# A change to a kernel

A Trainium2 kernel in Tile for eight cores. Each change is traced through the code before it is run; then its result is given, and at the end why.

## The inputs

From the reference program:

~~~python
D_MODEL = 2048
BATCH = 1
SEQ = 256
DEPTH = 1
CHUNK = 64
D_MIX = D_MODEL
D_A = D_MIX // 2
D_B = D_MIX - D_A
GROUP_DIM = 64
N_GROUPS_A = D_A // GROUP_DIM
N_GROUPS_B = D_B // GROUP_DIM
CONV_A_WIDTH = 3
CONV_B_WIDTH = 31
D_IN = 3 * D_A + 2 * D_B
D_FF = 4 * D_MODEL
EPS = 1e-6
HEAD_DIM = 128
H_A = 4
H_B = 6
H_C = 6
N_HEADS = H_A + H_B + H_C
H_SOFT = H_B + H_C
MIX_WIDTH = N_HEADS * HEAD_DIM
N_BRANCH = 3
D_FF_2 = -(-(8 * D_MODEL) // (3 * 256)) * 256
Q_BLOCK = 128
MOBA_BLOCK = 256
MOBA_TOPK = 3
MOBA_Q_CHUNK = 32
DILATIONS = ((128, 1), (512, 4), (2048, 16))
BAND_BLOCK = 128
N_BUCKETS = 32
MAX_DISTANCE = 2048
RMS_EPS = 1e-6
NEG_INF = -1e30
_drawn_inputs = setup_float32
def setup_float32(seed=0):
    out = dict(first_inputs(seed))
    for name, value in second_inputs(seed + 1).items():
        if name != "x":
            out[name + "_2"] = value
    return out
def setup_float32(seed=0):
    import zlib
    import numpy as np
    out = dict(_drawn_inputs(seed))
    spreads = {}
    factors = {'ln_b_gain': 5.358,
     'ln_b_bias': 6.458,
     'mix_post_gain': 3.519,
     'mlp_pre_gain': 4.043,
     'mlp_post_gain': 4.452,
     'g_mix_2': 8.0,
     'q_gain_2': 8.0,
     'k_gain_2': 8.0,
     'g_ffn_2': 6.31}
    for name, (base, spread) in spreads.items():
        noise = np.random.default_rng([zlib.crc32(name.encode()), seed]).standard_normal(out[name].shape)
        drawn = base * np.exp(spread * noise) if base else spread * noise
        out[name] = __import__('jax').numpy.asarray(drawn.astype(out[name].dtype))
    for name, factor in factors.items():
        out[name] = (out[name] * factor).astype(out[name].dtype)
    return out
def setup_inputs():
    return {k: jnp.asarray(v).astype(jnp.bfloat16) for k, v in setup_float32(0).items()}
~~~

## The kernel

This version passes the check below. Parts that the changes do not touch are left out, as marked.

~~~python
import math
import ml_dtypes
import numpy as np
import concourse.bass as bass
from concourse import mybir
AF = mybir.ActivationFunctionType
OP = mybir.AluOpType
BF = mybir.dt.bfloat16
F32 = mybir.dt.float32
HF = mybir.dt.float16
AX = mybir.AxisListType
ALL8 = [list(range(8))]
EPS = 1e-6
OWN = ("core_a", "core_b", "hbm")
RING = 31
def input_shard_spec():
    return {
        "conv_a_w": (None, None, OWN),
        "conv_b_w": (None, None, OWN),
        "conv_b_bias": (None, OWN),
        "w_out": (None, None, OWN),
        "ln_b_gain": (None, OWN),
# ... lines 23 to 32 left out
def bucket_of(d):
    if d < 16:
        return d
    return min(31, 16 + int(math.log(d / 16.0) / math.log(2048 / 16.0) * 16))
# ... lines 37 to 45 left out
        mult = (1 if d <= 128 else 0) + (1 if d % 4 == 0 else 0) + (1 if d % 16 == 0 else 0)
# ... lines 47 to 52 left out
def kernel(tc, ins, outs):
    nc = tc.nc
    V, S, T, P, SY = nc.vector, nc.scalar, nc.tensor, nc.gpsimd, nc.sync
# ... lines 56 to 64 left out
    def sync_after(inst, dep):
        tc.add_manual_dep(
            inst.ins, dep.ins.name,
            mybir.DependencyInfo(mybir.DependencyClass.Sync, mybir.DependencyReason.DATA),
            reason="paced load",
        )
    from contextlib import ExitStack
    table = {"load": None, "users": []}
    def order_after(inst, dep):
        tc.add_manual_dep(
            inst, dep.name,
            mybir.DependencyInfo(mybir.DependencyClass.NoSync, mybir.DependencyReason.SCHED_ONLY),
            reason="activation table",
        )
    def ACT(**kw):
        a = S.activation(**kw)
        if table["load"] is not None:
            order_after(a.ins, table["load"])
        table["users"].append(a.ins)
        return a
    def act_set(i):
        load = mybir.InstLoadActFuncSet(
            act_func_set_id=i, name=nc.get_next_instruction_name(), engine=mybir.EngineType.Activation,
            ins=[], outs=[])
        S.add_instruction(load)
        for u in table["users"]:
            order_after(load, u)
        table["load"], table["users"] = load, []
    with ExitStack() as es:
        es.enter_context(tc.manual_schedule(engines={
            mybir.EngineType.PE, mybir.EngineType.Activation, mybir.EngineType.SP}))
        cst = es.enter_context(tc.tile_pool(name="cst", bufs=1))
        act = es.enter_context(tc.tile_pool(name="act", bufs=1))
        sm = es.enter_context(tc.tile_pool(name="sm", bufs=2))
        wp = es.enter_context(tc.tile_pool(name="wp", bufs=RING))
        mm = es.enter_context(tc.tile_pool(name="mm", bufs=5, space=bass.MemoryType.PSUM))
        mi = es.enter_context(tc.tile_pool(name="mi", bufs=3, space=bass.MemoryType.PSUM))
        dr = es.enter_context(tc.tile_pool(name="dr", bufs=1, space=bass.MemoryType.DRAM))
        def acc(parts=128, n=256):
            return mm.tile([parts, n], F32, tag="mm", name="mmt")
        def misc(parts=128, n=256, dt=F32):
            return mi.tile([parts, n], dt, tag="mi", name="mit")
        def fs(nm):
            return sm.tile([128, 256], F32, tag="f", name=nm, bufs=10)
        def bs(nm, dt=BF):
            return sm.tile([128, 256], dt, tag="b", name=nm, bufs=8)
        def rsq(o, i, scale=1.0, bias=None, power=-0.5):
            ACT(out=o, in_=i, func=AF.Ln, scale=scale, bias=0.0 if bias is None else bias[:o.shape[0], :])
            return ACT(out=o, in_=o, func=AF.Exp, scale=power)
        def tt(eng, o, a, b, op):
            return eng.tensor_tensor(out=o, in0=a, in1=b, op=op)
        def bc(ap2, n):
            return ap2.unsqueeze(1).to_broadcast([128, n, ap2.shape[-1]])
        def ring(nm, dt=BF):
            return wp.tile([128, 8, 256], dt, tag="w", name=nm)
        def flat(t):
            return t[:].rearrange("p a b -> p (a b)")
        def wload(ap, after=None, w=256, rows=128):
            t = ring("wt")
            d = SY.dma_start(out=t[:rows, :, :w], in_=ap)
            if after is not None:
                sync_after(d, after)
            return t
# ... lines 128 to 130 left out
        identb = cst.tile([128, 128], BF, name="identb")
        S.dma_start(out=identb[:], in_=c_identb[:, :])
        rowsA = sm.tile([64, 128], BF, name="rowsA", bufs=1)
        rowsB = sm.tile([64, 128], BF, name="rowsB", bufs=1)
        v16 = lambda nm, n: ins[nm][0].rearrange("(a p) -> a p", p=128)
        S.dma_start(out=rowsA[0:16, :], in_=v16("mix_pre_gain", 16))
        S.dma_start(out=rowsA[16:47, :], in_=ins["conv_b_w"][0])
        S.dma_start(out=rowsA[47:50, :], in_=ins["conv_a_w"][0])
        identf = cst.tile([128, 128], F32, name="identf")
        P.dma_start(out=identf[:], in_=c_ident[:, :])
        epsc = cst.tile([128, 1], F32, name="epsc")
        V.memset(epsc[:], EPS)
        onesb = cst.tile([128, 128], BF, name="onesb")
        V.memset(onesb[:], 1.0)
        onesf = cst.tile([128, 128], F32, name="onesf")
# ... lines 146 to 163 left out
        rowsC = sm.tile([12, 128], BF, name="rowsC", bufs=1)
        P.dma_start(out=rowsC[:], in_=ins["q_gain_2"][0])
        relb = sm.tile([32, 12], BF, name="relb", bufs=1)
        S.dma_start(out=relb[:], in_=ins["rel_bias_2"][:, :])
        oneh = sm.tile([32, 512], BF, name="oneh", bufs=1)
        S.dma_start(out=oneh[:], in_=c_onehot[:, :])
        addc = sm.tile([12, 512], F32, tag="r5", name="addc", bufs=1)
        S.dma_start(out=addc[:], in_=c_addc[:, :])
        tbs = cst.tile([12, 512], BF, name="tbs")
# ... lines 173 to 175 left out
        wup = [wload(wu_v[n % 2, n // 2]) for n in range(5)]
        wd_v = ins["w_down"][0].rearrange("(r i p) n -> i p r n", i=8, p=128)
        vecT = cst.tile([128, 50], F32, name="vecT")
        vecB = cst.tile([128, 53], F32, name="vecB")
        vecC = cst.tile([128, 12], F32, name="vecC")
        g_pre, cbw, caw = vecT[:, 0:16], vecT[:, 16:47], vecT[:, 47:50]
        cbb, ln_g, ln_b, post1 = vecB[:, 0:1], vecB[:, 1:2], vecB[:, 2:3], vecB[:, 3:5]
        g_mlp, g_mix, post2, gffn, kgain = vecB[:, 5:21], vecB[:, 21:37], vecB[:, 37:39], vecB[:, 39:41], vecB[:, 41:53]
        def vec_transpose(dst, src, n):
            pA = misc(128, n, BF)
            T.transpose(pA[:], src[0:n, :], identb[0:n, 0:n])
            V.tensor_copy(dst[:], pA[:])
        sqj = flat(ring("sqj"))
        xss = sm.tile([128, 2], F32, name="xss")
        xr = sm.tile([128, 2], F32, name="xr")
        xT = act.tile([128, 2, 8, 256], BF, name="xT")
# ... lines 192 to 197 left out
        for a in range(2):
            for q in range(2):
                pt = mi.tile([128, 8, 128], BF, tag="mi", name="ptx")
# ... lines 201 to 211 left out
        Rx = cst.tile([128, 256], F32, tag="R", name="Rx", bufs=2)
        V.tensor_copy(Rx[:], pR[:])
        for k in range(16):
            V.scalar_tensor_tensor(out=uT[k % 2][:, k // 2, :], in0=xT[:, k % 2, k // 2, :], scalar=g_pre[:, k:k + 1],
                                   in1=Rx[:], op0=OP.mult, op1=OP.mult)
        x_own = cst.tile([128, 2, 256], F32, tag="own", name="x_own", bufs=2)
        V.tensor_copy(x_own[:], xT[:, :, bass.ds(pidv, 1), :].rearrange("p i o t -> p i (o t)"))
        dgt = [ring("dgw%d" % i)[:].rearrange("p a (b c) -> p (a b) c", c=128) for i in range(3)]
        dgw = [dgt[j // 16][:, j % 16, :] for j in range(34)]
        for j in range(34):
# ... lines 222 to 229 left out
        gpad = sm.tile([128, 286], HF, name="gpad", bufs=1)
# ... lines 231 to 234 left out
        cvp = sm.tile([128, 258], HF, name="cvp", bufs=1)
# ... lines 236 to 244 left out
        pcb = acc()
# ... lines 246 to 250 left out
        AGP = "R p f -> S p R f"
        AGS = "R p f -> S (R p) f"
        def send(cc, sem, dst, src, **kw):
            inc = cc.remote_dma_broadcast_einops(dst, src, remote_sem=sem, **kw)
            cc.wait_inc(sem, inc, acquire=[dst])
        def stat_row(sqs):
            pr = misc(1, 256)
            for n, s in enumerate(sqs):
                T.matmul(pr[:], lhsT=onesb[:, 0:1], rhs=s, start=n == 0, stop=n == len(sqs) - 1)
            row = sm.tile([1, 256], F32, tag="row", name="row")
            V.tensor_copy(row[:], pr[:])
            return row
        def gain_mul(o, i, g, n):
            if n % 8 in (3, 5, 7):
                V.tensor_scalar(out=o, in0=i, scalar1=g, scalar2=None, op0=OP.mult)
            else:
                ACT(out=o, in_=i, func=AF.Copy, scale=g)
        def sigmoid(x):
            e = fs("sge")
            V.tensor_scalar(out=e[:], in0=x[:], scalar1=-80.0, scalar2=None, op0=OP.max)
            ACT(out=e[:], in_=e[:], func=AF.Exp, scale=-1.0)
            ACT(out=e[:], in_=e[:], func=AF.Ln, bias=1.0)
            ACT(out=e[:], in_=e[:], func=AF.Exp, scale=-1.0)
            return e
        def stat_sum(dst):
            ps = misc()
            T.matmul(ps[:], lhsT=onesf[0:8, :], rhs=dst[:], start=True, stop=True)
            return ps
        def rms_from(ps, nm):
            r = cst.tile([128, 256], F32, tag="R", name=nm, bufs=2)
            rsq(r[:], ps[:], 1.0 / 2048, epsc)
            return r
        yas = bs("yas", HF)
        tt(V, yas[:], pca[:], bR[:], OP.mult)
        gcs = bs("gcs", HF)
        ACT(out=gcs[:], in_=pcb[:], func=AF.Identity, bias=cbb)
        gsq = bs("gsq")
        ACT(out=gsq[:], in_=pcb[:], func=AF.Square, bias=cbb)
        gf = fs("gf")
        ACT(out=gf[:], in_=pcb[:], func=AF.Identity, bias=cbb)
        act_set(6)
        yd = ring("yd", HF)
        ybd = ring("ybd", HF)
        lst = cst.tile([8, 512], F32, name="lst")
        with tc.collective(replica_groups=ALL8, shared_outs=[yd[:], ybd[:], lst[:]], sems=3) as cc:
            prl = misc(1, 512)
            T.matmul(prl[:, 0:256], lhsT=onesb[:, 0:1], rhs=gcs[:], start=True, stop=True)
            T.matmul(prl[:, 256:512], lhsT=onesb[:, 0:1], rhs=gsq[:], start=True, stop=True)
            lrow = sm.tile([1, 512], F32, tag="r5", name="lrow", bufs=1)
            e1a = V.tensor_scalar(out=lrow[:], in0=prl[:], scalar1=1.0 / 1024, scalar2=None, op0=OP.mult)
            send(cc, cc.sems[0], lst[:], lrow[:], repeat=AGS)
            send(cc, cc.sems[1], yd[:], yas[:], repeat=AGP)
            pl = misc(128, 512)
            T.matmul(pl[:], lhsT=onesf[0:8, :], rhs=lst[:], start=True, stop=True)
            lv = fs("lv")
            ACT(out=lv[:], in_=pl[:, 0:256], func=AF.Square)
            lt = fs("lt")
            tt(V, lt[:], gf[:], pl[:, 0:256], OP.subtract)
            tt(V, lv[:], pl[:, 256:512], lv[:], OP.subtract)
            V.tensor_scalar(out=lv[:], in0=lv[:], scalar1=0.0, scalar2=EPS, op0=OP.max, op1=OP.add)
            rsq(lv[:], lv[:])
            tt(V, lt[:], lt[:], lv[:], OP.mult)
            V.tensor_scalar(out=lt[:], in0=lt[:], scalar1=ln_g, scalar2=ln_b, op0=OP.mult, op1=OP.add)
            sl = sigmoid(lt)
            ybs = bs("ybs", HF)
            wup += [wload(wu_v[n % 2, n // 2], after=e1a) for n in range(5, 8)]
            wdn = [wload(wd_v[0], after=e1a)]
            e1b = tt(V, ybs[:], lt[:], sl[:], OP.mult)
            send(cc, cc.sems[2], ybd[:], ybs[:], repeat=AGP)
            wdn += [wload(wd_v[i], after=e1b) for i in (1, 2)]
        def two_piece(wt, rhs, m):
            p = acc()
            for i in range(2):
                for r in range(8):
                    T.matmul(p[:], lhsT=wt[i][:, r, m * 128:(m + 1) * 128], rhs=rhs(i, r),
                             start=(i == 0 and r == 0), stop=(i == 1 and r == 7))
            return p
        od = [ring("od%d" % m, HF) for m in range(2)]
        zd = [ring("zd%d" % i, HF) for i in range(8)]
        ost = cst.tile([8, 256], F32, tag="st", name="ost", bufs=3)
        hst = cst.tile([8, 256], F32, tag="st", name="hst", bufs=3)
        go = sm.tile([128, 2, 256], HF, name="go", bufs=1)
        with tc.collective(replica_groups=ALL8, shared_outs=[od[0][:], od[1][:], ost[:]], sems=3) as cc:
# ... lines 334 to 340 left out
            for m in range(2):
# ... lines 342 to 344 left out
                sqs.append(sq[:])
                e2a = V.tensor_scalar(out=go[:, m, :], in0=p[:], scalar1=post1[:, m:m + 1], scalar2=None, op0=OP.mult)
                if m == 0:
                    send(cc, cc.sems[0], od[0][:], go[:, 0, :], repeat=AGP)
            wdn += [wload(wd_v[i], after=e2a) for i in (3, 4)]
            row = stat_row(sqs)
            send(cc, cc.sems[2], ost[:], row[:], repeat=AGS)
            send(cc, cc.sems[1], od[1][:], go[:, 1, :], repeat=AGP)
            Ro = rms_from(stat_sum(ost), "Ro")
            Ro16 = bs("Ro16", HF)
            V.tensor_copy(Ro16[:], Ro[:])
            hT = act.tile([128, 2, 8, 256], HF, name="hT")
            hg = act.tile([128, 2, 8, 256], HF, tag="hg", name="hg")
            for i in range(2):
                for r in range(0, 8, 2):
                    t = sm.tile([128, 2, 256], HF, tag="ht", name="ht")
# ... lines 361 to 365 left out
            h_own = cst.tile([128, 2, 256], F32, tag="own", name="h_own", bufs=2)
            tt(P, h_own[:], go[:], bc(Ro[:], 2), OP.mult)
            tt(P, h_own[:], h_own[:], x_own[:], OP.add)
            hsq = sm.tile([128, 2, 256], BF, tag="hsq", name="hsq", bufs=1)
            tt(P, hsq[:], h_own[:], h_own[:], OP.mult)
        dtb = dr.tile([12, 32 * 513], BF, name="dtb")
        dtw = SY.dma_start(out=dtb[:, :].rearrange("h (q i) -> h q i", i=513)[:, :, 0:512],
                     in_=tbs[:].unsqueeze(1).to_broadcast([12, 32, 512]))
        sync_after(dtw, e2a)
        bias = [cst.tile([128, 256], BF, name="bias%d" % g) for g in range(4)]
        s0 = bass.ds(255 - pid * 32, 256)
        SY.dma_start(out=bias[0][:], in_=c_stick[:, s0])
# ... lines 378 to 381 left out
        gq16 = cst.tile([128, 16], F32, name="gq16")
        gk16 = cst.tile([128, 16], F32, name="gk16")
        ex16 = cst.tile([128, 16], F32, name="ex16")
# ... lines 385 to 389 left out
        V.tensor_scalar(out=gq16[:, 4:16], in0=vecC[:, 0:12], scalar1=128 ** -0.5, scalar2=None, op0=OP.mult)
        gq = cst.tile([128, 2], F32, name="gq")
        gk = cst.tile([128, 2], F32, name="gk")
        exq = cst.tile([128, 2], F32, name="exq")
# ... lines 394 to 396 left out
        with tc.collective(replica_groups=ALL8, shared_outs=[z[:] for z in zd] + [hst[:]], sems=9) as cc:
            zev = []
            def up_done(p, mt):
                zs = bs("zs", HF)
                rl = fs("rl")
                V.scalar_tensor_tensor(out=rl[:], in0=p[:], scalar=0.0, in1=R2[:], op0=OP.max, op1=OP.mult)
                zev.append(ACT(out=zs[:], in_=rl[:], func=AF.Square))
                if mt in (1, 3, 5):
                    wdn.append(wload(wd_v[5 + mt // 2], after=zev[-1]))
                send(cc, cc.sems[mt], zd[mt][:], zs[:], repeat=AGP)
            for b in range(4):
                ps = [acc() for _ in range(2)]
                if b == 0:
                    order = [(i, r, m) for i in range(2) for r in range(8) for m in range(2)]
                else:
                    order = [(i, r, m) for m in range(2) for i in range(2) for r in range(8)]
                for (i, r, m) in order:
                    T.matmul(ps[m][:], lhsT=wup[2 * b + i][:, r, m * 128:(m + 1) * 128], rhs=hg[:, i, r, :],
                             start=(i == 0 and r == 0), stop=(i == 1 and r == 7))
                    if b == 0 and (i, r, m) == (0, 5, 1):
                        row = stat_row([hsq[:, 0, :], hsq[:, 1, :]])
                        send(cc, cc.sems[8], hst[:], row[:], repeat=AGS)
                    if b == 0 and (i, r, m) == (1, 6, 1):
                        R2 = rms_from(stat_sum(hst), "R2")
                    if i == 1 and r == 7:
                        up_done(ps[m], 2 * b + m)
        w2v = ins["w_in_2"][0].rearrange("(r i p) (s n) -> s i p r n", i=2, p=128, n=2048)
        own = bass.ds(pid * 256, 256)
        wk, wq, wv = [[wload(w2v[s_, i][:, :, own], after=zev[7]) for i in range(2)] for s_ in (1, 0, 2)]
        w2g = ins["w_in_2"][0].rearrange("(r i p) (s n) -> s i p r n", i=2, p=128, n=2048)
        wg = [[wload(w2g[3, i][:, :, own], after=zev[7]) for i in range(2)]]
        fd = [ring("fd%d" % m, HF) for m in range(2)]
        fst = cst.tile([8, 256], F32, tag="st", name="fst", bufs=3)
        hst2 = cst.tile([8, 256], F32, tag="st", name="hst2", bufs=3)
        gz = sm.tile([128, 2, 256], HF, name="gz", bufs=1)
        with tc.collective(replica_groups=ALL8, shared_outs=[fd[0][:], fd[1][:], fst[:]], sems=3) as cc:
            pz = [acc() for _ in range(2)]
            for m, i in [(m, i) for i in range(4) for m in range(2)] + [(m, i) for m in range(2) for i in range(4, 8)]:
                if True:
                    for r in range(8):
                        T.matmul(pz[m][:], lhsT=wdn[i][:, r, m * 128:(m + 1) * 128], rhs=zd[i][:, r, :],
                                 start=(i == 0 and r == 0), stop=(i == 7 and r == 7))
            sqs = []
            for m in range(2):
                sq = bs("sq")
                ACT(out=sq[:], in_=pz[m][:], func=AF.Square)
                sqs.append(sq[:])
                e4a = V.tensor_scalar(out=gz[:, m, :], in0=pz[m][:], scalar1=post2[:, m:m + 1], scalar2=None, op0=OP.mult)
                if m == 0:
                    send(cc, cc.sems[0], fd[0][:], gz[:, 0, :], repeat=AGP)
            row = stat_row(sqs)
            send(cc, cc.sems[2], fst[:], row[:], repeat=AGS)
            send(cc, cc.sems[1], fd[1][:], gz[:, 1, :], repeat=AGP)
            wg += [[wload(w2g[4 + b, i][:, :, own], after=e4a) for i in range(2)] for b in range(2)]
            Rz = rms_from(stat_sum(fst), "Rz")
            Rz16 = bs("Rz16", HF)
            V.tensor_copy(Rz16[:], Rz[:])
            hm = act.tile([128, 2, 8, 256], HF, tag="hg", name="hm")
            for i in range(2):
                for r in range(0, 8, 2):
                    t = sm.tile([128, 2, 256], HF, tag="ht", name="ht")
# ... lines 458 to 462 left out
            h2_own = cst.tile([128, 2, 256], F32, tag="own", name="h2_own", bufs=2)
            tt(P, h2_own[:], gz[:], bc(Rz[:], 2), OP.mult)
            tt(P, h2_own[:], h2_own[:], h_own[:], OP.add)
            hsq2 = sm.tile([128, 2, 256], BF, tag="hsq", name="hsq2", bufs=1)
            tt(P, hsq2[:], h2_own[:], h2_own[:], OP.mult)
        kd = [ring("kd%d" % i, HF) for i in range(2)]
        vd = [ring("vd%d" % i) for i in range(2)]
        qd = cst.tile([128, 8, 2, 32], HF, name="qd")
        ksend = sm.tile([128, 2, 256], HF, name="ksend", bufs=1)
        vsend = sm.tile([128, 2, 256], BF, name="vsend", bufs=1)
        qsend = sm.tile([128, 8, 2, 32], HF, name="qsend", bufs=1)
        with tc.collective(replica_groups=ALL8,
                           shared_outs=[kd[0][:], kd[1][:], vd[0][:], vd[1][:], qd[:], hst2[:]], sems=6) as cc:
            def hmr(i, r):
                return hm[:, i, r, :]
            pk = [acc() for _ in range(4)]
            for i in range(2):
                for r in range(8):
                    for m in range(4):
                        T.matmul(pk[m][:], lhsT=(wk, wq)[m // 2][i][:, r, (m % 2) * 128:(m % 2 + 1) * 128],
                                 rhs=hmr(i, r), start=(i == 0 and r == 0), stop=(i == 1 and r == 7))
                    if (i, r) == (0, 5):
                        row = stat_row([hsq2[:, 0, :], hsq2[:, 1, :]])
                        send(cc, cc.sems[5], hst2[:], row[:], repeat=AGS)
            R3 = rms_from(stat_sum(hst2), "R3")
            pcol = misc(128, 2)
            for a in range(2):
                T.matmul(pcol[:, a:a + 1], lhsT=hst2[:, a * 128:(a + 1) * 128], rhs=onesf[0:8, 0:1],
                         start=True, stop=True)
            r3c = cst.tile([128, 2], F32, name="r3c")
            rsq(r3c[:], pcol[:], 1.0 / 2048, epsc)
            def headnorm(items, view, sends):
                st = []
                for (p, m, gain, dst) in items:
                    a = fs("hn")
                    tt(V, a[:], p[:], R3[:], OP.mult)
                    s = bs("hs")
                    ACT(out=s[:], in_=a[:], func=AF.Square)
                    st.append((a, s))
                rrs = []
                for n, (p, m, gain, dst) in enumerate(items):
                    pss = misc()
                    T.matmul(pss[:], lhsT=onesb[:], rhs=st[n][1][:], start=True, stop=True)
                    rr = fs("hr")
                    ACT(out=rr[:], in_=pss[:], func=AF.Ln, scale=1.0 / 128, bias=epsc[:])
                    rrs.append(rr)
                for n, (p, m, gain, dst) in enumerate(items):
                    rr = rrs[n]
                    ACT(out=rr[:], in_=rr[:], func=AF.Exp, scale=exq[:, m:m + 1])
                    V.scalar_tensor_tensor(out=dst, in0=view(st[n][0][:]), scalar=gain[:, m:m + 1], in1=view(rr[:]),
                                           op0=OP.mult, op1=OP.mult)
                    if sends:
                        sends[n]()
            headnorm([(pk[0], 0, gk, ksend[:, 0, :]), (pk[1], 1, gk, ksend[:, 1, :])], lambda a: a, [
                lambda: send(cc, cc.sems[0], kd[0][:], ksend[:, 0, :], repeat=AGP),
                lambda: send(cc, cc.sems[1], kd[1][:], ksend[:, 1, :], repeat=AGP)])
            headnorm([(pk[2], 0, gq, qsend[:, :, 0, :]), (pk[3], 1, gq, qsend[:, :, 1, :])],
                     lambda a: a.rearrange("p (s q) -> p s q", q=32), [])
            send(cc, cc.sems[4], qd[:], qsend[:], rearrange="R p S h q -> S p R h q")
            for a in range(2):
                pv = acc()
                for i in range(2):
                    for r in range(8):
                        T.matmul(pv[:], lhsT=hm[:, i, r, a * 128:(a + 1) * 128], rhs=wv[i][:, r, :],
                                 start=(i == 0 and r == 0), stop=(i == 1 and r == 7))
                e5 = ACT(out=vsend[:, a, :], in_=pv[:], func=AF.Copy, scale=r3c[:, a:a + 1])
                send(cc, cc.sems[2 + a], vd[a][:], vsend[:, a, :], repeat=AGP)
        wb_v = ins["w_branch_2"][0].rearrange("(i r p) n -> i p r n", p=128, r=8)
        wb = [wload(wb_v[i], after=e5) for i in range(2)]
        wo2_v = ins["w_out_2"][0].rearrange("(r i p) n -> i p r n", i=2, p=128)
        wo2 = [wload(wo2_v[i], after=e5) for i in range(2)]
        gate = [[None, None] for _ in range(3)]
        gin = {}
        def gate_mm(b):
            for m in range(2):
                p = two_piece(wg[b], hmr, m)
                a = fs("ga")
                tt(V, a[:], p[:], R3[:], OP.mult)
                gin[b, m] = a
        def gate_act(b):
            for m in range(2):
                e = sigmoid(gin[b, m])
                g = cst.tile([128, 256], BF, name="gate%d%d" % (b, m))
                V.tensor_copy(g[:], e[:])
                gate[b][m] = g
        aos = [sm.tile([128, 8, 32], BF, name="aos%d" % x, bufs=1) for x in range(2)]
# ... lines 549 to 551 left out
        def att_scores(g):
            ps = misc()
            for j in range(4):
                T.matmul(ps[32 * j:32 * j + 32, :], lhsT=qd[:, 2 * g + j // 2, j % 2, :],
                         rhs=kd[j % 2][:, 2 * g + j // 2, :], start=True, stop=True)
            z = sm.tile([128, 256], F32, tag="az", name="az", bufs=4)
            tt(V, z[:], ps[:], bias[g][:], OP.add)
            zs_[g] = z
        def att_stick():
# ... lines 561 to 570 left out
            tot = sm.tile([128, 1], F32, tag="tot", name="tot")
# ... lines 572 to 577 left out
        def att_soft(g):
            z = zs_[g]
            mx = sm.tile([128, 1], F32, tag="mx", name="mx", bufs=3)
            V.tensor_reduce(out=mx[:], in_=z[:], axis=AX.X, op=OP.max, negate=True)
            e = fs("ae")
            den = sm.tile([128, 1], F32, tag="den", name="den", bufs=3)
            ACT(out=e[:], in_=z[:], func=AF.Exp, bias=mx[:], accum_out=den[:])
            V.reciprocal(den[:], den[:])
            pn = bs("pn")
            V.tensor_scalar(out=pn[:], in0=e[:], scalar1=den[:], scalar2=None, op0=OP.mult)
            pns[g] = pn
        def att_out(g):
            pn = pns[g]
            pt = misc(128, 256, BF)
            for k in range(2):
                T.transpose(pt[:, k * 128:(k + 1) * 128], pn[:, k * 128:(k + 1) * 128], identb[:])
            pT = bs("pT")
            V.tensor_copy(pT[:], pt[:])
            po = misc(128, 128)
            for j in range(4):
                R, h = 2 * g + j // 2, j % 2
                for k in range(2):
                    T.matmul(po[:, 32 * j:32 * j + 32], lhsT=vd[k][:, R, h * 128:(h + 1) * 128],
                             rhs=pT[:, k * 128 + 32 * j:k * 128 + 32 * j + 32], start=k == 0, stop=k == 1)
            return ACT(out=aos[g // 2][:, 4 * (g % 2):4 * (g % 2) + 4, :],
                in_=po[:].rearrange("p (j q) -> p j q", q=32), func=AF.Copy)
        with tc.collective(replica_groups=ALL8, shared_outs=[aod[0][:], aod[1][:]], sems=2) as cc:
# ... lines 605 to 610 left out
            att_soft(3)
            gate_act(0)
            gate_mm(1)
            att_out(1)
            att_out(0)
            send(cc, cc.sems[0], aod[0][:], aos[0][:].rearrange("p j q -> p (j q)"), repeat=AGP)
            att_out(2)
            e6 = att_out(3)
            send(cc, cc.sems[1], aod[1][:], aos[1][:].rearrange("p j q -> p (j q)"), repeat=AGP)
            gate_act(1)
# ... lines 621 to 623 left out
        gu = []
        def gu_load(b, s_, after):
            w = 256 if b < 2 else 192
            cols = bass.ds(pid * 704 + b * 256, w)
            if s_ == 0:
                gu.append([])
            gu[b].append([wload(gu_v[s_, i][:, :, cols], w=w, after=after) for i in range(2)])
# ... lines 631 to 633 left out
        xst = cst.tile([8, 256], F32, tag="st", name="xst", bufs=3)
        heads = [range(0, 4), range(4, 10), range(10, 16)]
        with tc.collective(replica_groups=ALL8, shared_outs=[md[0][:], md[1][:], xd[0][:], xd[1][:], xst[:]],
                           sems=5) as cc:
            for m in range(2):
                terms = []
                for b in range(3):
                    p = acc()
                    hs = heads[b]
                    for hd in hs:
                        rhs = aod[hd // 8][:].rearrange("p r (j q) -> p j r q", q=32)[:, hd % 8]
                        T.matmul(p[:].rearrange("p (r q) -> p r q", q=32), lhsT=wb[hd // 8][:, hd % 8, m * 128:(m + 1) * 128],
                                 rhs=rhs, start=hd == hs[0], stop=hd == hs[-1])
                    t = fs("bt")
                    tt(V, t[:], p[:], gate[b][m][:], OP.mult)
                    terms.append(t)
                tt(V, terms[0][:], terms[0][:], terms[1][:], OP.add)
                ms = bs("ms")
                e7 = tt(V, ms[:], terms[0][:], terms[2][:], OP.add)
                send(cc, cc.sems[m], md[m][:], ms[:], repeat=AGP)
            gu_load(0, 1, e7)
            x2 = cst.tile([128, 2, 256], F32, tag="own", name="x2", bufs=2)
            px = [acc() for _ in range(2)]
# ... lines 657 to 669 left out
                sqs.append(sq[:])
            row = stat_row(sqs)
            send(cc, cc.sems[4], xst[:], row[:], repeat=AGS)
        for b in range(1, 3):
            for s_ in range(2):
                gu_load(b, s_, e8)
        ad = [ring("ad%d" % i) for i in range(6)]
        R4 = None
        x2tok = cst.tile([128, 2, 256], F32, tag="own", name="x2tok", bufs=2)
        with tc.collective(replica_groups=ALL8, shared_outs=[a[:] for a in ad], sems=6) as cc:
            for b in range(3):
# ... lines 681 to 695 left out
                for m in range(2):
# ... lines 697 to 700 left out
                    uR = fs("uR")
                    tt(V, uR[:n, :], ps[1, m][:], R4[:n, :], OP.mult)
                    az = bs("azs")
                    tt(V, az[:n, :], uR[:n, :], gR[:n, :], OP.mult)
                    i = 2 * b + m
                    send(cc, cc.sems[i], ad[i][:n], az[:n, :], repeat=AGP)
                if b == 0:
                    for a in range(2):
                        pxt = misc()
                        for m in range(2):
                            T.transpose(pxt[:, m * 128:(m + 1) * 128], x2[:, m, a * 128:(a + 1) * 128], identf[:])
                        V.tensor_copy(x2tok[:, a, :], pxt[:])
        d2_v = ins["w_down_2"][0].rearrange("(r k) n -> k r n", k=704)
        wd2 = [wload(d2_v[i * 128:(i + 1) * 128]) for i in range(5)] + [wload(d2_v[640:704], rows=64)]
        outd = [ring("outd%d" % a) for a in range(2)]
        with tc.collective(replica_groups=ALL8, shared_outs=[outd[0][:], outd[1][:]], sems=2) as cc:
            for a in range(2):
                p = acc()
                for i in range(6):
                    kk = 128 if i < 5 else 64
                    for r in range(8):
                        T.matmul(p[:], lhsT=ad[i][:kk, r, a * 128:(a + 1) * 128], rhs=wd2[i][:kk, r, :],
                                 start=(i == 0 and r == 0), stop=(i == 5 and r == 7))
                os_ = bs("os")
                tt(V, os_[:], p[:], x2tok[:, a, :], OP.add)
                send(cc, cc.sems[a], outd[a][:], os_[:], repeat=AGP)
                SY.dma_start(out=out[0, a * 128:(a + 1) * 128, :].rearrange("p (r n) -> p r n", r=8), in_=outd[a][:])
~~~

## The check

Each version is built for the chip and then run in the instruction-level simulator with its race detector on. The run must end, and the outputs must be finite and agree with the reference within bounds. A version can fail by a data race, a semaphore race, a deadlock, NaN or inf, wrong values, a read of memory that it has not written, or a refusal by the build. The simulator fills memory that was never written with NaN and refuses most reads of bytes that still belong to an earlier tile. Tile gives a tile its slot at its first write; tiles of one tag take their slots in the order in which the code first writes them, while other ready work may be reordered; a deadlock over slots is found when the kernel is built.

## Change 1, to the kernel above

~~~diff
--- before.py
+++ after.py
@@ -108,9 +108,11 @@
             return sm.tile([128, 256], F32, tag="f", name=nm, bufs=10)
         def bs(nm, dt=BF):
             return sm.tile([128, 256], dt, tag="b", name=nm, bufs=8)
+        rlast = [None]
         def rsq(o, i, scale=1.0, bias=None, power=-0.5):
             ACT(out=o, in_=i, func=AF.Ln, scale=scale, bias=0.0 if bias is None else bias[:o.shape[0], :])
-            return ACT(out=o, in_=o, func=AF.Exp, scale=power)
+            rlast[0] = ACT(out=o, in_=o, func=AF.Exp, scale=power)
+            return rlast[0]
         def tt(eng, o, a, b, op):
             return eng.tensor_tensor(out=o, in0=a, in1=b, op=op)
         def bc(ap2, n):
@@ -181,6 +183,10 @@
         g_pre, cbw, caw = vecT[:, 0:16], vecT[:, 16:47], vecT[:, 47:50]
         cbb, ln_g, ln_b, post1 = vecB[:, 0:1], vecB[:, 1:2], vecB[:, 2:3], vecB[:, 3:5]
         g_mlp, g_mix, post2, gffn, kgain = vecB[:, 5:21], vecB[:, 21:37], vecB[:, 37:39], vecB[:, 39:41], vecB[:, 41:53]
+        def warm(n, rhs):
+            p = misc()
+            for _ in range(n):
+                T.matmul(p[:], lhsT=identb[:], rhs=rhs, start=True, stop=True)
         def vec_transpose(dst, src, n):
             pA = misc(128, n, BF)
             T.transpose(pA[:], src[0:n, :], identb[0:n, 0:n])
@@ -214,6 +220,7 @@
         for k in range(16):
             V.scalar_tensor_tensor(out=uT[k % 2][:, k // 2, :], in0=xT[:, k % 2, k // 2, :], scalar=g_pre[:, k:k + 1],
                                    in1=Rx[:], op0=OP.mult, op1=OP.mult)
+        warm(14, xT[:, 0, 0, :])
         x_own = cst.tile([128, 2, 256], F32, tag="own", name="x_own", bufs=2)
         V.tensor_copy(x_own[:], xT[:, :, bass.ds(pidv, 1), :].rearrange("p i o t -> p i (o t)"))
         dgt = [ring("dgw%d" % i)[:].rearrange("p a (b c) -> p (a b) c", c=128) for i in range(3)]
@@ -286,36 +293,40 @@
         ACT(out=gcs[:], in_=pcb[:], func=AF.Identity, bias=cbb)
         gsq = bs("gsq")
         ACT(out=gsq[:], in_=pcb[:], func=AF.Square, bias=cbb)
-        gf = fs("gf")
-        ACT(out=gf[:], in_=pcb[:], func=AF.Identity, bias=cbb)
-        act_set(6)
         yd = ring("yd", HF)
         ybd = ring("ybd", HF)
         lst = cst.tile([8, 512], F32, name="lst")
         with tc.collective(replica_groups=ALL8, shared_outs=[yd[:], ybd[:], lst[:]], sems=3) as cc:
             prl = misc(1, 512)
             T.matmul(prl[:, 0:256], lhsT=onesb[:, 0:1], rhs=gcs[:], start=True, stop=True)
-            T.matmul(prl[:, 256:512], lhsT=onesb[:, 0:1], rhs=gsq[:], start=True, stop=True)
+            prs = misc(1, 256)
+            T.matmul(prs[:], lhsT=onesb[:, 0:1], rhs=gsq[:], start=True, stop=True)
             lrow = sm.tile([1, 512], F32, tag="r5", name="lrow", bufs=1)
-            e1a = V.tensor_scalar(out=lrow[:], in0=prl[:], scalar1=1.0 / 1024, scalar2=None, op0=OP.mult)
+            ACT(out=lrow[:, 0:256], in_=prl[:, 0:256], func=AF.Copy, scale=1.0 / 1024)
+            e1a = V.tensor_scalar(out=lrow[:, 256:512], in0=prs[:], scalar1=1.0 / 1024, scalar2=None, op0=OP.mult)
+            warm(10, gcs[:])
             send(cc, cc.sems[0], lst[:], lrow[:], repeat=AGS)
             send(cc, cc.sems[1], yd[:], yas[:], repeat=AGP)
-            pl = misc(128, 512)
-            T.matmul(pl[:], lhsT=onesf[0:8, :], rhs=lst[:], start=True, stop=True)
+            gf = fs("gf")
+            ACT(out=gf[:], in_=pcb[:], func=AF.Identity, bias=cbb)
+            act_set(6)
+            pl, pl2 = misc(), misc()
+            T.matmul(pl[:], lhsT=onesf[0:8, :], rhs=lst[:, 0:256], start=True, stop=True)
+            T.matmul(pl2[:], lhsT=onesf[0:8, :], rhs=lst[:, 256:512], start=True, stop=True)
             lv = fs("lv")
-            ACT(out=lv[:], in_=pl[:, 0:256], func=AF.Square)
+            ACT(out=lv[:], in_=pl[:], func=AF.Square)
             lt = fs("lt")
-            tt(V, lt[:], gf[:], pl[:, 0:256], OP.subtract)
-            tt(V, lv[:], pl[:, 256:512], lv[:], OP.subtract)
+            tt(V, lt[:], gf[:], pl[:], OP.subtract)
+            tt(V, lv[:], pl2[:], lv[:], OP.subtract)
             V.tensor_scalar(out=lv[:], in0=lv[:], scalar1=0.0, scalar2=EPS, op0=OP.max, op1=OP.add)
             rsq(lv[:], lv[:])
+            act_set(18)
             tt(V, lt[:], lt[:], lv[:], OP.mult)
-            V.tensor_scalar(out=lt[:], in0=lt[:], scalar1=ln_g, scalar2=ln_b, op0=OP.mult, op1=OP.add)
-            sl = sigmoid(lt)
-            ybs = bs("ybs", HF)
             wup += [wload(wu_v[n % 2, n // 2], after=e1a) for n in range(5, 8)]
             wdn = [wload(wd_v[0], after=e1a)]
-            e1b = tt(V, ybs[:], lt[:], sl[:], OP.mult)
+            ybs = bs("ybs", HF)
+            e1b = ACT(out=ybs[:], in_=lt[:], func=AF.Silu, scale=ln_g, bias=ln_b)
+            act_set(6)
             send(cc, cc.sems[2], ybd[:], ybs[:], repeat=AGP)
             wdn += [wload(wd_v[i], after=e1b) for i in (1, 2)]
         def two_piece(wt, rhs, m):
@@ -346,11 +357,14 @@
                 e2a = V.tensor_scalar(out=go[:, m, :], in0=p[:], scalar1=post1[:, m:m + 1], scalar2=None, op0=OP.mult)
                 if m == 0:
                     send(cc, cc.sems[0], od[0][:], go[:, 0, :], repeat=AGP)
+            warm(4, go[:, 0, :])
             wdn += [wload(wd_v[i], after=e2a) for i in (3, 4)]
             row = stat_row(sqs)
             send(cc, cc.sems[2], ost[:], row[:], repeat=AGS)
             send(cc, cc.sems[1], od[1][:], go[:, 1, :], repeat=AGP)
+            warm(6, go[:, 1, :])
             Ro = rms_from(stat_sum(ost), "Ro")
+            warm(12, go[:, 1, :])
             Ro16 = bs("Ro16", HF)
             V.tensor_copy(Ro16[:], Ro[:])
             hT = act.tile([128, 2, 8, 256], HF, name="hT")
@@ -367,7 +381,7 @@
             tt(P, h_own[:], go[:], bc(Ro[:], 2), OP.mult)
             tt(P, h_own[:], h_own[:], x_own[:], OP.add)
             hsq = sm.tile([128, 2, 256], BF, tag="hsq", name="hsq", bufs=1)
-            tt(P, hsq[:], h_own[:], h_own[:], OP.mult)
+            ACT(out=hsq[:], in_=h_own[:], func=AF.Square)
         dtb = dr.tile([12, 32 * 513], BF, name="dtb")
         dtw = SY.dma_start(out=dtb[:, :].rearrange("h (q i) -> h q i", i=513)[:, :, 0:512],
                      in_=tbs[:].unsqueeze(1).to_broadcast([12, 32, 512]))
@@ -404,27 +418,32 @@
                 if mt in (1, 3, 5):
                     wdn.append(wload(wd_v[5 + mt // 2], after=zev[-1]))
                 send(cc, cc.sems[mt], zd[mt][:], zs[:], repeat=AGP)
-            for b in range(4):
-                ps = [acc() for _ in range(2)]
-                if b == 0:
-                    order = [(i, r, m) for i in range(2) for r in range(8) for m in range(2)]
-                else:
-                    order = [(i, r, m) for m in range(2) for i in range(2) for r in range(8)]
-                for (i, r, m) in order:
-                    T.matmul(ps[m][:], lhsT=wup[2 * b + i][:, r, m * 128:(m + 1) * 128], rhs=hg[:, i, r, :],
+            def up_mm(b, order):
+                for n, (i, r, m) in enumerate(order):
+                    T.matmul(pu[b][m][:], lhsT=wup[2 * b + i][:, r, m * 128:(m + 1) * 128], rhs=hg[:, i, r, :],
                              start=(i == 0 and r == 0), stop=(i == 1 and r == 7))
-                    if b == 0 and (i, r, m) == (0, 5, 1):
+                    if b == 0 and n == 23:
                         row = stat_row([hsq[:, 0, :], hsq[:, 1, :]])
                         send(cc, cc.sems[8], hst[:], row[:], repeat=AGS)
-                    if b == 0 and (i, r, m) == (1, 6, 1):
-                        R2 = rms_from(stat_sum(hst), "R2")
-                    if i == 1 and r == 7:
-                        up_done(ps[m], 2 * b + m)
+            pu = {0: [acc() for _ in range(2)], 1: [acc() for _ in range(2)]}
+            seq = [[(i, r, m) for i in range(2) for r in range(8)] for m in range(2)]
+            up_mm(0, [(i, r, m) for i in range(2) for r in range(8) for m in range(2)])
+            up_mm(1, seq[0])
+            R2 = rms_from(stat_sum(hst), "R2")
+            up_done(pu[0][0], 0)
+            up_done(pu[0][1], 1)
+            up_mm(1, seq[1])
+            up_done(pu[1][0], 2)
+            up_done(pu[1][1], 3)
+            for b in range(2, 4):
+                pu[b] = [acc() for _ in range(2)]
+                for m in range(2):
+                    up_mm(b, seq[m])
+                    up_done(pu[b][m], 2 * b + m)
         w2v = ins["w_in_2"][0].rearrange("(r i p) (s n) -> s i p r n", i=2, p=128, n=2048)
         own = bass.ds(pid * 256, 256)
         wk, wq, wv = [[wload(w2v[s_, i][:, :, own], after=zev[7]) for i in range(2)] for s_ in (1, 0, 2)]
         w2g = ins["w_in_2"][0].rearrange("(r i p) (s n) -> s i p r n", i=2, p=128, n=2048)
-        wg = [[wload(w2g[3, i][:, :, own], after=zev[7]) for i in range(2)]]
         fd = [ring("fd%d" % m, HF) for m in range(2)]
         fst = cst.tile([8, 256], F32, tag="st", name="fst", bufs=3)
         hst2 = cst.tile([8, 256], F32, tag="st", name="hst2", bufs=3)
@@ -437,6 +456,7 @@
                         T.matmul(pz[m][:], lhsT=wdn[i][:, r, m * 128:(m + 1) * 128], rhs=zd[i][:, r, :],
                                  start=(i == 0 and r == 0), stop=(i == 7 and r == 7))
             sqs = []
+            warm(3, gz[:, 0, :])
             for m in range(2):
                 sq = bs("sq")
                 ACT(out=sq[:], in_=pz[m][:], func=AF.Square)
@@ -447,8 +467,10 @@
             row = stat_row(sqs)
             send(cc, cc.sems[2], fst[:], row[:], repeat=AGS)
             send(cc, cc.sems[1], fd[1][:], gz[:, 1, :], repeat=AGP)
-            wg += [[wload(w2g[4 + b, i][:, :, own], after=e4a) for i in range(2)] for b in range(2)]
+            warm(6, gz[:, 1, :])
             Rz = rms_from(stat_sum(fst), "Rz")
+            warm(12, gz[:, 1, :])
+            wg = [[wload(w2g[3 + b, i][:, :, own], after=rlast[0]) for i in range(2)] for b in range(3)]
             Rz16 = bs("Rz16", HF)
             V.tensor_copy(Rz16[:], Rz[:])
             hm = act.tile([128, 2, 8, 256], HF, tag="hg", name="hm")
@@ -464,7 +486,7 @@
             tt(P, h2_own[:], gz[:], bc(Rz[:], 2), OP.mult)
             tt(P, h2_own[:], h2_own[:], h_own[:], OP.add)
             hsq2 = sm.tile([128, 2, 256], BF, tag="hsq", name="hsq2", bufs=1)
-            tt(P, hsq2[:], h2_own[:], h2_own[:], OP.mult)
+            ACT(out=hsq2[:], in_=h2_own[:], func=AF.Square)
         kd = [ring("kd%d" % i, HF) for i in range(2)]
         vd = [ring("vd%d" % i) for i in range(2)]
         qd = cst.tile([128, 8, 2, 32], HF, name="qd")
@@ -481,10 +503,12 @@
                     for m in range(4):
                         T.matmul(pk[m][:], lhsT=(wk, wq)[m // 2][i][:, r, (m % 2) * 128:(m % 2 + 1) * 128],
                                  rhs=hmr(i, r), start=(i == 0 and r == 0), stop=(i == 1 and r == 7))
-                    if (i, r) == (0, 5):
+                    if (i, r) == (1, 5):
+                        ph3 = stat_sum(hst2)
+                    if (i, r) == (0, 6):
                         row = stat_row([hsq2[:, 0, :], hsq2[:, 1, :]])
                         send(cc, cc.sems[5], hst2[:], row[:], repeat=AGS)
-            R3 = rms_from(stat_sum(hst2), "R3")
+            R3 = rms_from(ph3, "R3")
             pcol = misc(128, 2)
             for a in range(2):
                 T.matmul(pcol[:, a:a + 1], lhsT=hst2[:, a * 128:(a + 1) * 128], rhs=onesf[0:8, 0:1],
@@ -513,18 +537,22 @@
                                            op0=OP.mult, op1=OP.mult)
                     if sends:
                         sends[n]()
-            headnorm([(pk[0], 0, gk, ksend[:, 0, :]), (pk[1], 1, gk, ksend[:, 1, :])], lambda a: a, [
-                lambda: send(cc, cc.sems[0], kd[0][:], ksend[:, 0, :], repeat=AGP),
-                lambda: send(cc, cc.sems[1], kd[1][:], ksend[:, 1, :], repeat=AGP)])
-            headnorm([(pk[2], 0, gq, qsend[:, :, 0, :]), (pk[3], 1, gq, qsend[:, :, 1, :])],
-                     lambda a: a.rearrange("p (s q) -> p s q", q=32), [])
-            send(cc, cc.sems[4], qd[:], qsend[:], rearrange="R p S h q -> S p R h q")
-            for a in range(2):
+            def v_mm(a):
                 pv = acc()
                 for i in range(2):
                     for r in range(8):
                         T.matmul(pv[:], lhsT=hm[:, i, r, a * 128:(a + 1) * 128], rhs=wv[i][:, r, :],
                                  start=(i == 0 and r == 0), stop=(i == 1 and r == 7))
+                return pv
+            pv0 = v_mm(0)
+            headnorm([(pk[0], 0, gk, ksend[:, 0, :]), (pk[1], 1, gk, ksend[:, 1, :])], lambda a: a, [
+                lambda: send(cc, cc.sems[0], kd[0][:], ksend[:, 0, :], repeat=AGP),
+                lambda: send(cc, cc.sems[1], kd[1][:], ksend[:, 1, :], repeat=AGP)])
+            pv1 = v_mm(1)
+            headnorm([(pk[2], 0, gq, qsend[:, :, 0, :]), (pk[3], 1, gq, qsend[:, :, 1, :])],
+                     lambda a: a.rearrange("p (s q) -> p s q", q=32), [])
+            send(cc, cc.sems[4], qd[:], qsend[:], rearrange="R p S h q -> S p R h q")
+            for a, pv in enumerate((pv0, pv1)):
                 e5 = ACT(out=vsend[:, a, :], in_=pv[:], func=AF.Copy, scale=r3c[:, a:a + 1])
                 send(cc, cc.sems[2 + a], vd[a][:], vsend[:, a, :], repeat=AGP)
         wb_v = ins["w_branch_2"][0].rearrange("(i r p) n -> i p r n", p=128, r=8)
@@ -586,13 +614,16 @@
             pn = bs("pn")
             V.tensor_scalar(out=pn[:], in0=e[:], scalar1=den[:], scalar2=None, op0=OP.mult)
             pns[g] = pn
-        def att_out(g):
+        pTs = [None] * 4
+        def att_tr(g):
             pn = pns[g]
             pt = misc(128, 256, BF)
             for k in range(2):
                 T.transpose(pt[:, k * 128:(k + 1) * 128], pn[:, k * 128:(k + 1) * 128], identb[:])
-            pT = bs("pT")
-            V.tensor_copy(pT[:], pt[:])
+            pTs[g] = bs("pT")
+            V.tensor_copy(pTs[g][:], pt[:])
+        def att_out(g):
+            pT = pTs[g]
             po = misc(128, 128)
             for j in range(4):
                 R, h = 2 * g + j // 2, j % 2
@@ -611,8 +642,12 @@
             att_soft(3)
             gate_act(0)
             gate_mm(1)
+            att_tr(1)
+            att_tr(0)
+            att_tr(2)
             att_out(1)
             att_out(0)
+            att_tr(3)
             send(cc, cc.sems[0], aod[0][:], aos[0][:].rearrange("p j q -> p (j q)"), repeat=AGP)
             att_out(2)
             e6 = att_out(3)
@@ -636,7 +671,7 @@
         with tc.collective(replica_groups=ALL8, shared_outs=[md[0][:], md[1][:], xd[0][:], xd[1][:], xst[:]],
                            sems=5) as cc:
             for m in range(2):
-                terms = []
+                ms = bs("ms")
                 for b in range(3):
                     p = acc()
                     hs = heads[b]
@@ -644,12 +679,15 @@
                         rhs = aod[hd // 8][:].rearrange("p r (j q) -> p j r q", q=32)[:, hd % 8]
                         T.matmul(p[:].rearrange("p (r q) -> p r q", q=32), lhsT=wb[hd // 8][:, hd % 8, m * 128:(m + 1) * 128],
                                  rhs=rhs, start=hd == hs[0], stop=hd == hs[-1])
-                    t = fs("bt")
+                    t = bs("bt", HF)
                     tt(V, t[:], p[:], gate[b][m][:], OP.mult)
-                    terms.append(t)
-                tt(V, terms[0][:], terms[0][:], terms[1][:], OP.add)
-                ms = bs("ms")
-                e7 = tt(V, ms[:], terms[0][:], terms[2][:], OP.add)
+                    if b == 0:
+                        t0 = t
+                    elif b == 1:
+                        t1 = bs("bt1", HF)
+                        tt(V, t1[:], t0[:], t[:], OP.add)
+                    else:
+                        e7 = tt(V, ms[:], t1[:], t[:], OP.add)
                 send(cc, cc.sems[m], md[m][:], ms[:], repeat=AGP)
             gu_load(0, 1, e7)
             x2 = cst.tile([128, 2, 256], F32, tag="own", name="x2", bufs=2)
@@ -670,9 +708,9 @@
                 sqs.append(sq[:])
             row = stat_row(sqs)
             send(cc, cc.sems[4], xst[:], row[:], repeat=AGS)
-        for b in range(1, 3):
-            for s_ in range(2):
-                gu_load(b, s_, e8)
+        for s_ in range(2):
+            gu_load(1, s_, e8)
+        d2_v = ins["w_down_2"][0].rearrange("(r k) n -> k r n", k=704)
         ad = [ring("ad%d" % i) for i in range(6)]
         R4 = None
         x2tok = cst.tile([128, 2, 256], F32, tag="own", name="x2tok", bufs=2)
@@ -701,8 +739,15 @@
                     uR = fs("uR")
                     tt(V, uR[:n, :], ps[1, m][:], R4[:n, :], OP.mult)
                     az = bs("azs")
-                    tt(V, az[:n, :], uR[:n, :], gR[:n, :], OP.mult)
+                    eaz = tt(V, az[:n, :], uR[:n, :], gR[:n, :], OP.mult)
                     i = 2 * b + m
+                    if i == 1:
+                        for s_ in range(2):
+                            gu_load(2, s_, eaz)
+                    elif i == 3:
+                        wd2 = [wload(d2_v[n * 128:(n + 1) * 128], after=eaz) for n in range(4)]
+                    elif i == 4:
+                        wd2 += [wload(d2_v[512:640], after=eaz), wload(d2_v[640:704], rows=64)]
                     send(cc, cc.sems[i], ad[i][:n], az[:n, :], repeat=AGP)
                 if b == 0:
                     for a in range(2):
@@ -710,18 +755,18 @@
                         for m in range(2):
                             T.transpose(pxt[:, m * 128:(m + 1) * 128], x2[:, m, a * 128:(a + 1) * 128], identf[:])
                         V.tensor_copy(x2tok[:, a, :], pxt[:])
-        d2_v = ins["w_down_2"][0].rearrange("(r k) n -> k r n", k=704)
-        wd2 = [wload(d2_v[i * 128:(i + 1) * 128]) for i in range(5)] + [wload(d2_v[640:704], rows=64)]
-        outd = [ring("outd%d" % a) for a in range(2)]
-        with tc.collective(replica_groups=ALL8, shared_outs=[outd[0][:], outd[1][:]], sems=2) as cc:
-            for a in range(2):
-                p = acc()
+        outd = [ring("outd0")[:]] + [flat(ring("outd%d" % n))[:, 0:1024].rearrange("p (r n) -> p r n", r=8) for n in (1, 2)]
+        with tc.collective(replica_groups=ALL8, shared_outs=outd, sems=3) as cc:
+            for a, c0, cn in ((0, 0, 256), (1, 0, 128), (1, 128, 128)):
+                p = acc(128, cn)
                 for i in range(6):
                     kk = 128 if i < 5 else 64
                     for r in range(8):
-                        T.matmul(p[:], lhsT=ad[i][:kk, r, a * 128:(a + 1) * 128], rhs=wd2[i][:kk, r, :],
+                        T.matmul(p[:], lhsT=ad[i][:kk, r, a * 128:(a + 1) * 128], rhs=wd2[i][:kk, r, c0:c0 + cn],
                                  start=(i == 0 and r == 0), stop=(i == 5 and r == 7))
-                os_ = bs("os")
-                tt(V, os_[:], p[:], x2tok[:, a, :], OP.add)
-                send(cc, cc.sems[a], outd[a][:], os_[:], repeat=AGP)
-                SY.dma_start(out=out[0, a * 128:(a + 1) * 128, :].rearrange("p (r n) -> p r n", r=8), in_=outd[a][:])
+                os_ = sm.tile([128, cn], BF, tag="os%d" % cn, name="os")
+                tt(V, os_[:], p[:], x2tok[:, a, c0:c0 + cn], OP.add)
+                n = a + (c0 > 0)
+                send(cc, cc.sems[n], outd[n], os_[:], repeat=AGP)
+                SY.dma_start(out=out[0, a * 128:(a + 1) * 128, :].rearrange("p (r n) -> p r n", r=8)[:, :, c0:c0 + cn],
+                             in_=outd[n])
~~~

### Trace

1. Hunks in order.
 - `rsq`: stores its last ACT in `rlast[0]`.
 - `warm(n, rhs)`: new; one `mi` tile, n matmuls with `identb` and `rhs`, result never read.
 - `warm(14, xT[:, 0, 0, :])`: after the `uT` loop.
 - First collective: `prl` split into `prl`/`prs`, `lrow` written by ACT and V, `warm(10, gcs[:])`, `gf` and `act_set(6)` moved later, `pl`/`pl2`, Silu under `act_set(18)` replaces `sigmoid`.
 - `go` phase: warms 4, 6 and 12 on `go`; `hsq` moves from P to ACT.
 - Up phase: `up_mm`, four `acc` tiles up front, `R2` later.
 - Down phase: `wg` loads moved; `warm(3, gz[:, 0, :])` before the evacuation loop; warms 6 and 12 on `gz[:, 1, :]`; `hsq2` on ACT.
 - K/Q/V: `ph3` earlier, `v_mm` interleaved.
 - Attention: `att_tr` split from `att_out`.
 - Branch sum: tag "f" float tiles become tag "b" HF tiles.
 - Tail: `gu_load(2)` and `wd2` moved, three `outd` buffers, 3 semaphores.

2. `warm` itself. `p = misc()` is [128, 256] F32, 1 KiB, one bank. Each matmul has `start=True, stop=True`, so each overwrites. `identb` is written by an early `S.dma_start`. A bf16 `lhsT` against an HF `rhs` already occurs at `lhsT=onesb[:, 0:1], rhs=gcs[:]`. The legality of the operands gives no trouble; what remains per call is whether `rhs` was written.

3. `xT[:, 0, 0, :]`: the `uT` loop directly above reads `xT[:, k % 2, k // 2, :]` for k = 0 to 15, so slice (0, 0) has a writer before it, in the left-out lines. `gcs` is written by `ACT(out=gcs[:], in_=pcb[:], ...)` before its warm. Both are written first.

4. First collective, `mi` has 3 slots. First writes: `prl`, `prs`, the warm tile, `pl`, `pl2`. Does `pl` wait for ever? It can take `prl`'s slot, released after the ACT writing `lrow[:, 0:256]`; that ACT precedes `gf` and the `pl` readers in ACT order. `pl2` can take `prs`'s slot, released by `e1a`. Neither depends on `pl`, so no cycle. `lrow` halves 0:256 and 256:512 are both written before `send(cc, cc.sems[0], ...)`.

5. Silu: `in_=lt[:]` with `scale=ln_g, bias=ln_b`, both [128, 1] pointers, gives silu(ln_g·lt + ln_b), the same as lt·sigmoid(lt) after the removed affine. The Trainium skill's ScalarE page says that a function missing from the active set gives a wrong result without a fault; whether set 18 holds Silu is not stated there. `act_set(6)` follows, so the later Ln and Exp return to the earlier set. This remains a small open doubt.

6. `go` warms: `warm(4, go[:, 0, :])` stands after the `for m in range(2)` loop, whose `e2a` writes `go[:, m, :]` for m = 0 and 1. `warm(6, go[:, 1, :])` and `warm(12, ...)` come later still. All read written bytes. `hsq` on ACT reads `h_own` after P's add; Tile orders the pair by the tile dependency.

7. Up phase, `mm` has 5 slots. `pu[0]` and `pu[1]` take 4. At b = 0, n = 23 is (i, r, m) = (1, 3, 1), and `stat_row` sends `hst`. `up_mm(1, seq[0])` runs, then `R2` is built, then `up_done(pu[0][0], 0)`, so `R2` exists before its first use. `pu[2][0]` takes the fifth slot and `pu[2][1]` one that `up_done` released. `zev` gains mt = 0..7 in order, so `zev[7]` exists. No cycle here.

8. Down phase. `gz = sm.tile([128, 2, 256], HF, name="gz", bufs=1)` is only the tile() call. The next writer is `e4a = V.tensor_scalar(out=gz[:, m, :], in0=pz[m][:], ...)`, inside `for m in range(2)`. In the new text the order is: the `pz` matmuls, `sqs = []`, `warm(3, gz[:, 0, :])`, then that loop. Does anything write `gz[:, 0, :]` before the warm?

9. Every printed mention of `gz` is: the tile call, the new warm, `e4a`, the two sends, the two later warms, and `tt(P, h2_own[:], gz[:], ...)`. No lines between the tile call and the loop are left out. The three matmuls are traced before the only writer, so dependency tracking can give them no producer; instead `e4a` for m = 0 becomes a write after their read. With that dependency, no reordering can place the warm after the write.

10. What do these matmuls read? The tile name `gz` is its own tag with one buffer, and a slot is given at first write, which has not happened. The bytes are therefore unwritten under this tile: fresh NaN, or data of something earlier. `rhs` covers 128 × 256 HF elements. The product goes to a misc tile that nobody reads, so NaN would not reach the output, but the read of unwritten memory is itself a failure. It occurs on every core and every schedule.

11. Later warms `gz[:, 1, :]` stand after the loop and are fine. `wg` loads follow `rlast[0]`, which is `Rz`'s Exp, since `rms_from` calls `rsq` just before.

12. K/Q/V: `pk` takes 4 `mm` slots and `pv0` the fifth; `pv1` needs one released by the first `headnorm`, which reads `pk[0]` and `pk[1]` without needing `pv1`. `ph3` at (1, 5) follows the `hst2` send at (0, 6). `r3c` precedes the V evacuation. These close.

13. Attention: `att_tr(1), (0), (2)` fill `pTs` before `att_out(1), (0), (2)`, and `att_tr(3)` precedes `att_out(3)`. Four `pn` and four `pT` fit the 8 "b" slots; lines of `att_stick` are left out. Branch sum: `ms` is created early but written last; t0, t, t1 and `ms` stay within 8.

14. Tail: `gu_load(2)` at i = 1 precedes b = 2's use; `wd2` gets 4 entries at i = 3 and 2 at i = 4, six in all, before the last collective. `outd` indices n = 0, 1, 2 match 3 semaphores; the width-128 views are 8 × 128 = 1024 columns of 2048.

15. Weighing: the certain fault is `warm(3, gz[:, 0, :])` ahead of the first write of `gz`. It should be met as a read of never-written memory; a refusal at build time for a tile with no slot is the nearest alternative, and NaN in the product the next. The Silu set is only an open doubt. The forecast is an uninitialised read.

Verdict before the run: it reads memory that it has not written, or goes out of bounds (chance of passing: 4 in 100).

### Result

The version read memory that it had not written, or went out of bounds.

~~~text
concourse.bass_interp.WorkerFailure: Worker process crashed during simulation: 1 (exit code 1), 2 (exit code 1), 3 (exit code 1), 5 (exit code 1), 6 (exit code 1), 8 (exit code 1)
Worker 1 raised RuntimeError: Attempt to read data for sbuf tensor gz_941 (id: 143) accessed memory that's uninitialized
(The other workers' errors are in this exception's `raised`, and on stderr.)
~~~

## Trying a fix

Steps 8 to 10 found this fault. The message's `gz_941` (id 143), an uninitialised SBUF read, is the `gz` read by `warm(3, gz[:, 0, :])` before `e4a`. The filler needs a written operand in the same place; `go[:, 1, :]` has one, and no other printed warm precedes its writer.

~~~diff
--- before.py
+++ after.py
@@ -457,5 +457,5 @@
                                  start=(i == 0 and r == 0), stop=(i == 7 and r == 7))
             sqs = []
-            warm(3, gz[:, 0, :])
+            warm(3, go[:, 1, :])
             for m in range(2):
                 sq = bs("sq")
~~~

`go` was fully written by `e2a`, is HF like `gz`, and its one-buffer tag is its own, so a later read holds back no tile. The warm keeps its place and its one of three `mi` slots. The build already accepted the slot order. What remains is a fault the early stop hid, such as whether set 18 holds Silu, or a race in the moved sends; the trace found neither to be certain. Chance of passing: 88 in 100.

The patched version passed the check.

The run confirms that with `go[:, 1, :]` in place of the unwritten operand the check passes; it was not run on a chip. This cures the fault: the three matmuls stay where they were and read bytes that `e2a` wrote. It gives up only an earlier release of `go`. Calling the warm below the evacuation loop should also do, but that was not run. That "no other printed warm precedes its writer" is likely for `xT`, whose writer is left out.

## Why change 1 failed

The rule that decides the case, that a matmul's read of unwritten memory is a failure, comes from the check's description, which lists such a read; that the unused result does not excuse it here is shown by the printed result. Before the change, every printed read of `gz` stood after the write of the bytes it reads: the send of `gz[:, 0, :]` inside the loop, just after `e4a` for m = 0, and the others after the loop.

On a chip only the checker would likely object (not run). `p` in `warm` is never read, `gz` has its own single buffer, and later matmul groups in that bank begin with `start=True`; by the Trainium skill's PSUM page such a first matmul clears the bits and overwrites, so stale bytes or NaN do not reach an output.

The trace in hindsight. Steps 8 to 10 decided it, and they hold. Recounted: n = 23 is (1, 3, 1), the 1024-column view is 8 × 128, and `wd2` gets 4 + 2 entries.

The patched version keeps Silu under `act_set(18)` and passed, so the doubt in step 5 is settled for the simulator only; the set's contents are still not printed. Step 3 rested on left-out lines for the writer of `xT`, and step 13 partly on the left-out `att_stick`; the patched version keeps both places too. Step 10's alternative of earlier data is closed: the bytes were uninitialized.

To carry over. When dummy matmuls are added to keep the PE busy, find the write of the bytes that each operand reads and check that it precedes the call in program order; an unread result does not excuse an unwritten input under this check.
